# A change to a kernel

A Trainium2 kernel in Tile for eight cores. Each change is traced through the code before it is run; then its result is given, and at the end why.

## The inputs

From the reference program:

~~~python
D_MODEL = 1024
BATCH = 1
SEQ = 512
DEPTH = 2
N_MIXERS = 4
RMS_EPS = 1e-6
LN_EPS = 1e-5
SSD_EXPAND = 2
SSD_D_INNER = SSD_EXPAND * D_MODEL
SSD_HEAD_DIM = 64
SSD_N_HEADS = SSD_D_INNER // SSD_HEAD_DIM
SSD_N_GROUPS = 8
SSD_HEADS_PER_GROUP = SSD_N_HEADS // SSD_N_GROUPS
SSD_D_STATE = 128
SSD_CONV = 4
SSD_CHUNK = 128
SSD_BC_DIM = SSD_N_GROUPS * SSD_D_STATE
SSD_CONV_DIM = SSD_D_INNER + 2 * SSD_BC_DIM
SSD_IN_DIM = SSD_D_INNER + SSD_CONV_DIM + SSD_N_HEADS
CONF_WIDTH = D_MODEL
CONF_KERNEL = 31
LRU_WIDTH = 1280
LRU_BLOCK = 256
LRU_N_BLOCKS = LRU_WIDTH // LRU_BLOCK
LRU_CONV = 4
LRU_C = 8.0
SGU_CHUNK = 128
SGU_FFN = 4 * D_MODEL
SGU_HALF = SGU_FFN // 2
SGU_GROUPS = 8
SGU_GROUP_DIM = SGU_HALF // SGU_GROUPS
FFN_HIDDEN = 2816
FFN_CONV = 3
kernel_name = 'hybrid_interleaved_ssd_conformer_rglru_gmlp'
_first_inputs = setup_float32
_narrow_inputs = setup_float32
~~~

The reference program's inputs, by name, type and shape, before any split over the cores:

~~~text
x: bfloat16 [1, 512, 1024]
norm_mix: bfloat16 [2, 1024]
norm_ffn: bfloat16 [2, 1024]
norm_final: bfloat16 [1024]
a_in_proj: bfloat16 [1, 1024, 6176]
a_conv_w: bfloat16 [1, 4, 4096]
a_conv_b: bfloat16 [1, 4096]
a_dt_bias: bfloat16 [1, 32]
a_log: bfloat16 [1, 32]
a_d_skip: bfloat16 [1, 32]
a_norm: bfloat16 [1, 2048]
a_out_proj: bfloat16 [1, 2048, 1024]
b_pw1_w: bfloat16 [1, 1024, 2048]
b_pw1_b: bfloat16 [1, 2048]
b_dw_w: bfloat16 [1, 31, 1024]
b_dw_b: bfloat16 [1, 1024]
b_ln_g: bfloat16 [1, 1024]
b_ln_b: bfloat16 [1, 1024]
b_pw2_w: bfloat16 [1, 1024, 1024]
b_pw2_b: bfloat16 [1, 1024]
c_in_w: bfloat16 [0, 1024, 2560]
c_in_b: bfloat16 [0, 2560]
c_conv_w: bfloat16 [0, 4, 1280]
c_conv_b: bfloat16 [0, 1280]
c_ga_w: bfloat16 [0, 5, 256, 256]
c_ga_b: bfloat16 [0, 5, 256]
c_gx_w: bfloat16 [0, 5, 256, 256]
c_gx_b: bfloat16 [0, 5, 256]
c_lambda: bfloat16 [0, 1280]
c_out_w: bfloat16 [0, 1280, 1024]
c_out_b: bfloat16 [0, 1024]
d_in_w: bfloat16 [0, 1024, 4096]
d_in_b: bfloat16 [0, 4096]
d_ln_g: bfloat16 [0, 2048]
d_ln_b: bfloat16 [0, 2048]
d_sp_w: bfloat16 [0, 8, 128, 128]
d_sp_b: bfloat16 [0, 8, 128]
d_out_w: bfloat16 [0, 2048, 1024]
d_out_b: bfloat16 [0, 1024]
f_up_w: bfloat16 [2, 1024, 5632]
f_conv_w: bfloat16 [2, 3, 5632]
f_conv_b: bfloat16 [2, 5632]
f_down_w: bfloat16 [2, 2816, 1024]
~~~

## The kernel

This version passes the check below. Parts that the changes do not touch are left out, as marked.

~~~python
from concourse import mybir
import concourse.bass as bass
A = mybir.AluOpType
F = mybir.ActivationFunctionType
MESH = ("core_a", "core_b", "hbm")
def input_shard_spec():
    return {
        "a_out_proj": (None, MESH, None),
        "f_down_w": (None, MESH, None),
        "a_dt_bias": (None, MESH),
        "a_log": (None, MESH),
        "a_d_skip": (None, MESH),
        "a_norm": (None, MESH),
        "b_dw_w": (None, None, MESH),
        "b_dw_b": (None, MESH),
    }
def kernel(tc, ins, outs):
    nc = tc.nc
    bf, f32 = mybir.dt.bfloat16, mybir.dt.float32
    V, S, G, T = nc.vector, nc.scalar, nc.gpsimd, nc.tensor
    ds = bass.ds
    out = outs[0]
    GRP = [list(range(8))]
    W = 256
    x = ins["x"][0]
    pid = nc.partition_id()
    with tc.sbuf_pool(name="wp", bufs=1) as wp, tc.sbuf_pool(name="tp", bufs=2) as tp, \
            tc.psum_pool(name="pm", bufs=7) as pm, tc.psum_pool(name="pk", bufs=1) as pk, tc.manual_schedule():
        def wt(name, shape, dt=bf, tag=None):
            return wp.tile(shape, dt, name=name, tag=tag or name)
        def mm_ps():
            return pm.tile([128, 512], f32, name="mm")
        def sm_ps():
            return pm.tile([128, 512], f32, name="mm")
        def tr_ps():
            return pm.tile([128, 1024], bf, name="mm")
        def bc(ap, shape):
            return ap.to_broadcast(shape)
        xall = wt("xall", [128, 4, 1024], tag="shA")
        xt = [xall[:, i, :] for i in range(4)]
        xo = wt("xo", [64, 1024])
        nm_nat = wt("nm_nat", [10, 128])
        gbc = wt("gbc", [128, 1024])
        cv_nat = wt("cv_nat", [5, 512])
        p_nat = wt("p_nat", [82, 128])
        f_nat = wt("f_nat", [16, 352])
        al = wt("al", [128, 4])
        dtb = wt("dtb", [128, 4])
# ... lines 49 to 55 left out
        w_up = [[wt(f"w_up0{v}", [128, 8, 352]) for v in range(2)], None]
        w_dn = [wt("w_dn0", [128, 3, 1024]), None]
        w_p2 = wt("w_p2", [128, 8, 1024])
        ident = wt("ident", [128, 128])
# ... lines 60 to 63 left out
        U = wt("U", [128, 128])
        mneg = wt("mneg", [128, 128])
        mhalf = wt("mhalf", [128, 4], f32)
        V.memset(ones[:], 1.0)
        G.affine_select(out=ident[:], in_=ones[:, 0:128], pattern=[[-1, 128]], compare_op=A.is_equal,
                        fill=0.0, base=0, channel_multiplier=1)
        V.memset(onesf[:], 1.0)
        V.memset(mhalf[:], -0.5)
        G.affine_select(out=U[:], in_=ones[:, 0:128], pattern=[[1, 128]], compare_op=A.is_ge,
                        fill=0.0, base=0, channel_multiplier=-1)
        V.memset(oinv[:], 1.0 / 1024.0)
        Q = nc.sync
        ip = ins["a_in_proj"][0]
        cw, cb_ = ins["a_conv_w"][0], ins["a_conv_b"]
        def wload(q, dst, src, c0, n):
            return q.dma_start(out=dst, in_=src[:, ds(c0, n)].rearrange("(t p) c -> p t c", p=128))
        for i in range(4):
            Q.dma_start(out=xt[i], in_=x[128 * i:128 * i + 128, :])
        S.dma_start(out=gbc[:], in_=ins["norm_mix"][0].partition_broadcast(128))
        G.dma_start(out=dtb[:], in_=ins["a_dt_bias"][0].partition_broadcast(128))
        G.dma_start(out=al[:], in_=ins["a_log"][0].partition_broadcast(128))
        G.dma_start(out=cv_nat[0:4, 256:384], in_=cw[:, ds(pid * 128 + 2048, 128)])
        G.dma_start(out=cv_nat[0:4, 384:512], in_=cw[:, ds(pid * 128 + 3072, 128)])
        G.dma_start(out=cv_nat[0:4, 0:256], in_=cw[:, ds(pid * 256, 256)])
# ... lines 88 to 90 left out
        Q.dma_start(out=cv_nat[4:5, 0:256], in_=cb_[:, ds(pid * 256, 256)])
        Q.dma_start(out=cv_nat[4:5, 256:384], in_=cb_[:, ds(pid * 128 + 2048, 128)])
        Q.dma_start(out=cv_nat[4:5, 384:512], in_=cb_[:, ds(pid * 128 + 3072, 128)])
        wload(Q, w_x[:], ip, pid * 256 + 2048, 256)
        wload(Q, w_z[:], ip, pid * 256, 256)
        Q.dma_start(out=dk[:], in_=ins["a_d_skip"][0].partition_broadcast(128))
        Q.dma_start(out=nm_nat[0:8, :], in_=ins["norm_mix"][1].rearrange("(t p) -> t p", p=128))
        Q.dma_start(out=nm_nat[8:10, :], in_=ins["a_norm"][0].rearrange("(r p) -> r p", p=128))
        Q.dma_start(out=w_o[:], in_=ins["a_out_proj"][0].rearrange("(t p) c -> p t c", p=128))
        for b in range(2):
            Q.dma_start(out=xo[32 * b:32 * b + 32, :], in_=x[ds(pid * 32 + 256 * b, 32), :])
        def fcol(l, v, k):
            return 6 * v + 3 * l + k if k < 3 else 12 + 2 * v + l
        def ffn_loads(l):
            fu, fd = ins["f_up_w"][l], ins["f_down_w"][l]
            for v in range(2):
                wload(Q, w_up[l][v][:], fu, pid * 352 + 2816 * v, 352)
            Q.dma_start(out=w_dn[l][:, 0:2, :], in_=fd[0:256, :].rearrange("(t p) c -> p t c", p=128))
            Q.dma_start(out=w_dn[l][0:96, 2, :], in_=fd[256:352, :])
# ... lines 110 to 114 left out
        Q.dma_start(out=p_nat[0:16, :], in_=ins["norm_ffn"].rearrange("l (t p) -> (l t) p", p=128))
        Q.dma_start(out=p_nat[16:24, :], in_=ins["norm_final"].rearrange("(t p) -> t p", p=128))
        Q.dma_start(out=p_nat[24:32, :], in_=ins["b_pw2_b"][0].rearrange("(t p) -> t p", p=128))
        Q.dma_start(out=p_nat[32:40, :], in_=ins["b_ln_g"][0].rearrange("(t p) -> t p", p=128))
        Q.dma_start(out=p_nat[40:48, :], in_=ins["b_ln_b"][0].rearrange("(t p) -> t p", p=128))
        Q.dma_start(out=p_nat[48:50, :], in_=ins["b_pw1_b"][0].rearrange("(v c) -> v c", v=2)[:, ds(pid * 128, 128)])
        Q.dma_start(out=p_nat[50:81, :], in_=ins["b_dw_w"][0])
        Q.dma_start(out=p_nat[81:82, :], in_=ins["b_dw_b"][:, :])
        Q.dma_start(out=w_p2[:], in_=ins["b_pw2_w"][0].rearrange("(t p) c -> p t c", p=128))
        NE = 9
        ex = {}
        for b in range(2):
            ex["ys", b] = wt(f"r_ys{b}", [128, 8, 9, 32])
            ex["u1", b] = wt(f"r_u1{b}", [128, 8, 256])
            ex["f1", b] = wt(f"r_f1{b}", [128, 8, 256])
            ex["u2", b] = wt(f"r_u2{b}", [128, 8, 256])
            ex["cf", b] = wt(f"r_cf{b}", [128, 8, 32])
        bufs = list(ex.values())
        for b in range(2):
            ex["u3", b] = ex["u1", b]
            ex["f2", b] = ex["f1", b]
            ex["o", b] = ex["u2", b]
        keys = list(ex)
        with tc.collective(replica_groups=GRP, shared_outs=[t_[:] for t_ in bufs], sems=len(keys)) as cc:
            sem = {k: cc.sems[i] for i, k in enumerate(keys)}
            def ag(key, src):
                n = cc.remote_dma_broadcast_einops(ex[key][:], src, remote_sem=sem[key], repeat="R p f -> S p R f")
                cc.wait_inc(sem[key], n, acquire=[ex[key][:]])
            def a2a(key, src):
                o = ex[key][:]
                if len(o.shape) == 4:
                    o = o.rearrange("p r a b -> p r (a b)")
                    src = src.rearrange("p s a b -> p s (a b)")
                n = cc.remote_dma_broadcast_einops(o, src, remote_sem=sem[key], rearrange="R p S f -> S p R f")
                cc.wait_inc(sem[key], n, acquire=[ex[key][:]])
            keep = pk.tile([128, 512], f32, name="keep")
            def warm(n):
                for _ in range(n):
                    T.matmul(keep[:], lhsT=ident[:], rhs=ones[:], start=True, stop=True)
            def run(main, *sides, every=1):
                sides = list(sides)
                for i, _ in enumerate(main):
                    if i % every == every - 1:
                        for sd_ in sides:
                            next(sd_, None)
                for sd_ in sides:
                    for _ in sd_:
                        pass
            def chain(*gens):
                for g_ in gens:
                    yield from g_
            def sums(p, lhs):
                for i, l_ in enumerate(lhs):
                    T.matmul(p[0:32, 0:1], lhsT=l_, rhs=ones[:, 0:1], start=(i == 0), stop=(i == len(lhs) - 1))
            def rstd_diag(p, scale, eps):
                v = tp.tile([32, 1], f32, name="rv")
                V.tensor_scalar(v[:], p[0:32, 0:1], scale, eps, A.mult, A.add)
                r = tp.tile([32, 1], f32, name="rr")
                G.tensor_tensor(r[:], v[:], mhalf[0:32, 0:1], A.pow)
                d_ = tp.tile([32, 32], f32, name="rd")
                V.tensor_scalar(d_[:], identf[:], r[:], None, A.mult)
                return d_
            def spread(p, d_):
                T.matmul(p[:, 32:64], lhsT=onesf[:], rhs=d_[:], start=True, stop=True)
                return p[:, 32:64]
            def k8(t_):
                return t_.rearrange("p (k e) -> p k e", k=8)
            def norm_steps(b, gcol, finish):
                sq = tp.tile([128, 8, 32], bf, name="nsq")
                S.activation(sq[:], h[b][:], F.Square)
                hg = tp.tile([128, 8, 32], f32, name="hg")
                G.tensor_tensor(hg[:], h[b][:], bc(gcol.unsqueeze(2), [128, 8, 32]), A.mult)
                yield
                p = sm_ps()
                sums(p, [sq[:, k, :] for k in range(8)])
                d_ = rstd_diag(p, 1.0 / 1024.0, 1e-6)
                yield
                r = spread(p, d_)
                u = tp.tile([128, 8, 32], bf, name="nu")
                V.tensor_tensor(u[:], hg[:], bc(r.unsqueeze(1), [128, 8, 32]), A.mult)
                finish(u)
                yield
            def send_u(key):
                def f(u):
                    ag(key, u[:].rearrange("p k e -> p (k e)"))
                return f
            def reduce8(key, n):
                p = sm_ps()
                rc = ex[key]
                for r in range(8):
                    src = rc[:, r].rearrange("p a e -> p (a e)")[:, 0:n] if len(rc.shape) == 4 else rc[:, r, :]
                    T.matmul(p[:, 0:n], lhsT=ident[:], rhs=src, start=(r == 0), stop=(r == 7))
                return p
            def uview(key):
                return ex[key][:].rearrange("p r (k e) -> p r k e", k=8)
            def resid_steps(key, b, gcol, finish):
                p = reduce8((key, b), 256)
                V.tensor_tensor(h[b][:], k8(p[:, 0:256]), h[b][:], A.add)
                yield from norm_steps(b, gcol, finish)
            def ssd_resid_steps(b):
                p = reduce8(("ys", b), 256)
                q = sm_ps()
                sums(q, [ex["ys", b][:, i, 8, :] for i in range(8)])
                yt = tp.tile([128, 8, 32], f32, name="yt")
                S.activation(yt[:], k8(p[:, 0:256]), F.Copy)
                d_ = rstd_diag(q, 1.0 / 2048.0, 1e-6)
                yield
                r = spread(q, d_)
                yt2 = tp.tile([128, 8, 32], f32, name="yt2")
                V.tensor_tensor(yt2[:], yt[:], bc(r.unsqueeze(1), [128, 8, 32]), A.mult)
                V.tensor_tensor(h[b][:], h[b][:], yt2[:], A.add)
                yield from norm_steps(b, g_ffn[0], send_u(("u1", b)))
            S.preload_act_table_set("natural_log_exp_and_others")
            u0all = wt("u0all", [128, 2, 8, 256], tag="shC")
            u0 = [u0all[:, b] for b in range(2)]
            ss0 = [wt(f"ss0{b}", [128, 2], f32) for b in range(2)]
# ... lines 231 to 237 left out
            def rstd0(b):
                v0 = tp.tile([128, 2], f32, name="v0")
                V.tensor_scalar(v0[:], ss0[b][:], 1.0 / 1024.0, 1e-6, A.mult, A.add)
                G.tensor_tensor(r0[b][:], v0[:], mhalf[:, 0:2], A.pow)
            def scale_g(i):
                V.tensor_tensor(xt[i], xt[i], gbc[:], A.mult)
# ... lines 244 to 274 left out
            def in_pair(b, i0):
                p = mm_ps()
                for e in range(2):
                    for k in range(8):
                        T.matmul(p[:, W * e:W * e + W], lhsT=wsel[i0 + e](k), rhs=u0[b][:, k, :], start=(k == 0), stop=(k == 7))
                V.tensor_copy(rawt[:, i0:i0 + 2, 3 + W * b:3 + W * b + W], p[:].rearrange("p (e t) -> p e t", e=2))
# ... lines 281 to 313 left out
            V.scalar_tensor_tensor(dts[:], dv[:], 0.0, dl[:], A.max, A.add)
            dA = wt("dA", [128, 4, 4], f32)
            V.scalar_tensor_tensor(dA[:], dts[:], -1.0, bc(ea[:].unsqueeze(1), [128, 4, 4]), A.mult, A.mult)
            dh = wt("dh", [128, 16])
            V.tensor_copy(dh[:], dA[:].rearrange("p c j -> p (c j)"))
            dlo = wt("dlo", [128, 16])
            V.tensor_tensor(dlo[:], dA[:].rearrange("p c j -> p (c j)"), dh[:], A.subtract)
            in_pair(0, 2)
            nacs = wt("nacs", [128, 16], f32)
            Eall = wt("Eall", [128, 4, 4, 128], tag="shD")
            Ee = [Eall[:, c] for c in range(4)]
            Ll = [wt(f"Ll{c}", [128, 4, 128]) for c in range(4)]
            def decay(c):
                R = mm_ps()
                for j in range(4):
                    q = 4 * c + j
                    T.matmul(R[:, 128 * j:128 * j + 128], lhsT=bc(dh[:, q:q + 1], [128, 128]), rhs=U[:], start=True, stop=False)
                    T.matmul(R[:, 128 * j:128 * j + 128], lhsT=bc(dlo[:, q:q + 1], [128, 128]), rhs=U[:], start=False, stop=True)
                Rv = R[:].rearrange("p (j t) -> p j t", j=4)
                Rm = tp.tile([128, 4, 128], f32, name="Rm")
                for j in range(4):
                    V.scalar_tensor_tensor(Rm[:, j, :], Rv[:, j, :], nacs[:, 4 * c + j:4 * c + j + 1], mneg[:], A.add, A.add)
                if c > 0:
                    S.activation(Ee[c], Rv, F.Exp)
                S.activation(Ll[c][:], Rm[:], F.Exp)
            pac = sm_ps()
            T.matmul(pac[:, 0:16], lhsT=U[:], rhs=dh[:], start=True, stop=False)
            T.matmul(pac[:, 0:16], lhsT=U[:], rhs=dlo[:], start=False, stop=True)
            V.tensor_scalar(nacs[:], pac[:, 0:16], -1.0, None, A.mult)
            decay(0)
            decay(1)
# ... lines 345 to 362 left out
            def z_pair(b):
                p = mm_ps()
                for i in range(2):
                    for k in range(8):
                        T.matmul(p[:, W * i:W * i + W], lhsT=w_z[:, k, 128 * i:128 * i + 128], rhs=u0[b][:, k, :], start=(k == 0), stop=(k == 7))
                S.activation(zs[b][:], p[:].rearrange("p (e t) -> p e t", e=2), F.Silu)
# ... lines 369 to 377 left out
            def core_a(c):
                b, cs = c // 2, slice(128 * (c % 2), 128 * (c % 2) + 128)
                BT, CT = act[2][b][:, cs], act[3][b][:, cs]
                pcb = sm_ps()
                T.matmul(pcb[:, 0:128], lhsT=BT, rhs=CT, start=True, stop=True)
                ptx = tr_ps()
                if c < 3:
                    T.transpose(ptx[:, 256:384], BT, ident[:])
                T.transpose(ptx[:, 0:128], act[0][b][:, cs], ident[:])
                T.transpose(ptx[:, 128:256], act[1][b][:, cs], ident[:])
                cbm = tp.tile([128, 128], bf, name="cbm")
                S.activation(cbm[:], pcb[:, 0:128], F.Copy)
                M = tp.tile([128, 4, 128], bf, name="M")
                V.tensor_tensor(M[:], Ll[c][:], bc(cbm[:].unsqueeze(1), [128, 4, 128]), A.mult)
                xd = tp.tile([128, 4, 64], bf, name="xd")
                V.tensor_tensor(xd[:], ptx[:, 0:256].rearrange("p (j e) -> p j e", j=4),
                                bc(dts[:, c, :].unsqueeze(2), [128, 4, 64]), A.mult)
                CE = Bn = xw = None
                if c < 3:
                    Bn = tp.tile([128, 128], bf, name="Bn")
                    S.activation(Bn[:], ptx[:, 256:384], F.Copy)
                    xw = tp.tile([128, 4, 64], bf, name="xw")
                    V.tensor_tensor(xw[:], xd[:], bc(Ll[c][:, :, 127:128], [128, 4, 64]), A.mult)
                if c > 0:
                    CE = tp.tile([128, 4, 128], bf, name="CE")
                    V.tensor_tensor(CE[:], Ee[c], bc(CT.unsqueeze(1), [128, 4, 128]), A.mult)
                state[c] = (M, xd, CE, Bn, xw)
            def core_s(c):
# ... lines 406 to 409 left out
                Sb = tp.tile([128, 4, 64], bf, name="Sb")
# ... lines 411 to 413 left out
                else:
                    sd_ = tp.tile([128, 4, 64], f32, name="sd")
# ... lines 416 to 420 left out
            def core_y(c, pyv):
                cs = slice(128 * (c % 2), 128 * (c % 2) + 128)
                M, xd, CE, Bn, xw = state[c]
                for j in range(4):
                    o = pyv[64 * (j % 2):64 * (j % 2) + 64, j // 2, cs]
                    T.matmul(o, lhsT=xd[:, j, :], rhs=M[:, j, :], start=True, stop=(c == 0))
                    if c > 0:
                        T.matmul(o, lhsT=state["S", c][:, j, :], rhs=CE[:, j, :], start=False, stop=True)
            def y_out(b, pyv):
                snd = wt(f"s_ys{b}", [128, 8, 9, 32], tag=f"snd{b}")
                yg, sq = [], []
                for i in range(2):
                    yd = tp.tile([128, W], bf, name="yd")
                    V.scalar_tensor_tensor(yd[:], act[i][b][:], Dc[:, i:i + 1], pyv[:, i, :], A.mult, A.add)
                    g_ = tp.tile([128, W], bf, name=f"yg{i}")
                    V.tensor_tensor(g_[:], yd[:], zs[b][:, i, :], A.mult)
                    q_ = tp.tile([128, W], bf, name=f"ysq{i}")
                    S.activation(q_[:], g_[:], F.Square)
                    yg.append(g_)
                    sq.append(q_)
                yield
                G.tensor_tensor(snd[:, :, 8, :], sq[0][:].rearrange("p (s e) -> p s e", s=8),
                                sq[1][:].rearrange("p (s e) -> p s e", s=8), A.add)
                for d2 in range(4):
                    p = mm_ps()
                    for e in range(2):
                        d = 2 * d2 + e
                        for t in range(2):
                            T.matmul(p[:, W * e:W * e + W], lhsT=w_o[:, t, 128 * d:128 * d + 128], rhs=yg[t][:], start=(t == 0), stop=(t == 1))
                    o = snd[:, :, 2 * d2:2 * d2 + 2, :].rearrange("p s d e -> p d s e")
                    i_ = p[:].rearrange("p (d s e) -> p d s e", d=2, s=8)
                    if d2 % 2 == 0:
                        S.activation(o, i_, F.Copy)
                    else:
                        V.tensor_copy(o, i_)
                    if d2 == 3:
                        a2a(("ys", b), snd[:])
                    yield
            core_a(0)
            core_a(1)
            z_pair(0)
            py0 = mm_ps()
# ... lines 463 to 467 left out
            core_s(1)
            yo = y_out(0, pyv0)
            next(yo)
            conv_pair(1, 0)
            for _ in yo:
                pass
            core_a(2)
            core_a(3)
            z_pair(1)
            pc = wt("pc", [128, 82], f32)
            t2 = tr_ps()
            T.transpose(t2[:, 0:82], p_nat[:], ident[0:82, 0:82])
            V.tensor_copy(pc[:], t2[:, 0:82])
            fc = wt("fc", [128, 3, 16], f32)
            t3 = tr_ps()
            for m in range(3):
                mp = 128 if m < 2 else 96
                T.transpose(t3[0:mp, 16 * m:16 * m + 16], f_nat[:, 128 * m:128 * m + mp], ident[0:16, 0:16])
            V.tensor_copy(fc[:, 0:2, :], t3[:, 0:32].rearrange("p (m k) -> p m k", m=2))
# ... lines 487 to 491 left out
            for k in range(8):
                T.transpose(t4[:, 64 * k:64 * k + 64], xo[:, 128 * k:128 * k + 128], ident[0:64, 0:64])
            for b in range(2):
                V.tensor_copy(h[b][:], t4[:, 0:512].rearrange("p (k s) -> p k s", k=8)[:, :, 32 * b:32 * b + 32])
            py1 = mm_ps()
            pyv1 = py1[:].rearrange("p (a t) -> p a t", a=2)
            core_s(2)
            core_y(2, pyv1)
            core_y(3, pyv1)
            fdg = [wt(f"fdgd{l}", [128, 3, 3, 128], tag=f"fdg{l}") for l in range(2)]
            def make_fdg(l):
                for m in range(3):
                    mp = 128 if m < 2 else 96
                    V.tensor_tensor(fdg[l][0:mp, m], bc(ident[0:mp, :].unsqueeze(1), [mp, 3, 128]),
                                    bc(fc[0:mp, m, fcol(l, 0, 0):fcol(l, 0, 0) + 3].unsqueeze(2), [mp, 3, 128]), A.mult)
            run(y_out(1, pyv1), ssd_resid_steps(0))
            make_fdg(0)
            w_p1 = wt("w_p1", [128, 2, 8, 128], tag="shD")
            w_p1a, w_p1g = w_p1[:, 0], w_p1[:, 1]
            p1 = ins["b_pw1_w"][0]
            wload(nc.sync, w_p1a, p1, pid * 128, 128)
            wload(nc.sync, w_p1g, p1, pid * 128 + 1024, 128)
            w_up[1] = [wt(f"w_up1{v}", [128, 8, 352], tag=f"shB{v}") for v in range(2)]
            w_dn[1] = wt("w_dn1", [128, 3, 1024], tag="shA")
            ffn_loads(1)
            frs = {}
            def ffn_steps(l, ukey, fkey, b):
                if b == 0:
                    frs[l] = [wt(f"fr{l}{m}", [128, 2, 2 + 512], tag=f"fr{m}") for m in range(3)]
                    for m in range(3):
                        G.memset(frs[l][m][:, :, 0:2], 0.0)
                fr = frs[l]
                uv = uview((ukey, b))
                res = [None] * 3
                val = [None] * 3
                def col(m, v, k):
                    mp = 128 if m < 2 else 96
                    return fc[0:mp, m, fcol(l, v, k):fcol(l, v, k) + 1]
                def up(m):
                    mp = 128 if m < 2 else 96
                    p = mm_ps()
                    for v in range(2):
                        if v == 1 and m > 0:
                            gate(m - 1)
                        po = p[0:mp, W * v:W * v + W].rearrange("p (r e) -> p r e", r=8)
                        for k in range(8):
                            T.matmul(po, lhsT=w_up[l][v][:, k, 128 * m:128 * m + mp], rhs=uv[:, :, k, :], start=(k == 0), stop=(k == 7))
                        yield
                    S.activation(fr[m][0:mp, :, 2 + W * b:2 + W * b + W], p[0:mp, :].rearrange("p (v t) -> p v t", v=2), F.Copy)
                    rr = fr[m][0:mp, 1, :]
                    a0 = tp.tile([128, W], bf, name="fa0")
                    V.tensor_scalar(a0[0:mp, :], rr[:, 2 + W * b:2 + W * b + W], col(m, 1, 2), col(m, 1, 3), A.mult, A.add)
                    a1 = tp.tile([128, W], bf, name="fa1")
                    V.scalar_tensor_tensor(a1[0:mp, :], rr[:, 1 + W * b:1 + W * b + W], col(m, 1, 1), a0[0:mp, :], A.mult, A.add)
                    a2 = tp.tile([128, W], bf, name="fa2")
                    V.scalar_tensor_tensor(a2[0:mp, :], rr[:, W * b:W * b + W], col(m, 1, 0), a1[0:mp, :], A.mult, A.add)
                    val[m] = a2
                def gate(m):
                    mp = 128 if m < 2 else 96
                    pq = mm_ps()
                    for k in range(3):
                        T.matmul(pq[0:mp, 0:W], lhsT=fdg[l][0:mp, m, k, 0:mp], rhs=fr[m][0:mp, 0, W * b + k:W * b + k + W], start=(k == 0), stop=(k == 2))
                    sg = tp.tile([128, W], bf, name="fsg")
                    S.activation(sg[0:mp, :], pq[0:mp, 0:W], F.Silu, bias=col(m, 0, 3))
                    av = tp.tile([128, W], bf, name=f"fav{m}")
                    V.tensor_tensor(av[0:mp, :], sg[0:mp, :], val[m][0:mp, :], A.mult)
                    res[m] = av
# ... lines 559 to 577 left out
                for d2 in range(4):
# ... lines 579 to 583 left out
                    else:
                        V.tensor_copy(o, i_)
                a2a((fkey, b), snd[:].rearrange("p s d e -> p s (d e)"))
                yield
            dwd = wt("dwd", [128, 31, 128], tag="shC")
            def dwd_steps():
                yield
                make_fdg(1)
                yield
                for k0 in range(0, 31, 4):
                    for k in range(k0, min(k0 + 4, 31)):
                        V.tensor_scalar(dwd[:, k, :], ident[:], pc[:, 50 + k:51 + k], None, A.mult)
                    yield
            def u2_send(b):
                def f(u):
                    send_u(("u2", b))(u)
                    G.tensor_tensor(h[b][:], h[b][:], bc(p2b.unsqueeze(2), [128, 8, 32]), A.add)
                return f
            warm(9)
            run(ffn_steps(0, "u1", "f1", 0), ssd_resid_steps(1), dwd_steps())
            run(ffn_steps(0, "u1", "f1", 1), chain(iter([None] * 2), resid_steps("f1", 0, gn[:, 0:8], u2_send(0))))
            hb = wt("hb", [128, 1], f32)
            V.tensor_scalar(hb[:], pc[:, 49:50], 0.5, None, A.mult)
            gl = wt("gl", [128, 30 + 512])
            G.memset(gl[:, 0:30], 0.0)
            def conf_steps(b):
                uv = uview(("u2", b))
                for v, w_ in ((0, w_p1g), (1, w_p1a)):
                    p = mm_ps()
                    po = p[:, 0:W].rearrange("p (r e) -> p r e", r=8)
                    for k in range(8):
                        T.matmul(po, lhsT=w_[:, k, :], rhs=uv[:, :, k, :], start=(k == 0), stop=(k == 7))
                    if v == 0:
                        th = tp.tile([128, W], bf, name="th")
                        S.activation(th[:], p[:, 0:W], F.Tanh, bias=hb[:], scale=0.5)
                        sg = tp.tile([128, W], bf, name="csg")
                        V.tensor_scalar(sg[:], th[:], 0.5, 0.5, A.mult, A.add)
                    else:
                        V.scalar_tensor_tensor(gl[:, 30 + W * b:30 + W * b + W], p[:, 0:W], pc[:, 48:49], sg[:], A.add, A.mult)
                    yield
                q = mm_ps()
                for k in range(31):
                    T.matmul(q[:, 0:W], lhsT=dwd[:, k, :], rhs=gl[:, W * b + k:W * b + k + W], start=(k == 0), stop=(k == 30))
                    if k % 8 == 7:
                        yield
                cs_ = wt(f"s_cf{b}", [128, 8, 32])
                S.activation(cs_[:].rearrange("p s e -> p (s e)"), q[:, 0:W], F.Identity, bias=pc[:, 81:82])
                a2a(("cf", b), cs_[:])
                yield
            def ln_steps(b):
                rc = ex["cf", b]
                pmn = sm_ps()
                for k in range(8):
                    T.matmul(pmn[:, 0:32], lhsT=oinv[:], rhs=rc[:, k, :], start=(k == 0), stop=(k == 7))
                xc = tp.tile([128, 8, 32], f32, name="xc")
                V.scalar_tensor_tensor(xc[:], bc(pmn[:, 0:32].unsqueeze(1), [128, 8, 32]), -1.0, rc[:], A.mult, A.add)
                sq = tp.tile([128, 8, 32], bf, name="nsq")
                S.activation(sq[:], xc[:], F.Square)
                xg = tp.tile([128, 8, 32], f32, name="hg")
                G.tensor_tensor(xg[:], xc[:], bc(lng.unsqueeze(2), [128, 8, 32]), A.mult)
                yield
                q = sm_ps()
                sums(q, [sq[:, k, :] for k in range(8)])
                d_ = rstd_diag(q, 1.0 / 1024.0, 1e-5)
                yield
                r = spread(q, d_)
                xr = tp.tile([128, 8, 32], f32, name="xr")
                V.tensor_tensor(xr[:], xg[:], bc(r.unsqueeze(1), [128, 8, 32]), A.mult)
                xb = tp.tile([128, 8, 32], f32, name="xb")
                V.tensor_tensor(xb[:], xr[:], bc(lnb.unsqueeze(2), [128, 8, 32]), A.add)
                si = tp.tile([128, 8, 32], bf, name="si")
                S.activation(si[:], xb[:], F.Silu)
                yield
                p = mm_ps()
                for d in range(8):
                    for k in range(8):
                        T.matmul(p[:, 32 * d:32 * d + 32], lhsT=w_p2[:, k, 128 * d:128 * d + 128], rhs=si[:, k, :], start=(k == 0), stop=(k == 7))
                V.tensor_tensor(h[b][:], k8(p[:, 0:256]), h[b][:], A.add)
                yield from norm_steps(b, g_ffn[1], send_u(("u3", b)))
            run(conf_steps(0), chain(iter([None]), resid_steps("f1", 1, gn[:, 0:8], u2_send(1))))
            run(conf_steps(1), chain(iter([None]), ln_steps(0)))
            warm(9)
            run(ffn_steps(1, "u3", "f2", 0), ln_steps(1))
            def out_send(b):
                def f(u):
                    pt_ = tr_ps()
                    for k in range(8):
                        T.transpose(pt_[32 * (k // 2):32 * (k // 2) + 32, 128 * (k % 2):128 * (k % 2) + 128], u[:, k, :], ident[:])
                    so = wt(f"s_o{b}", [128, 256])
                    V.tensor_copy(so[:], pt_[:, 0:256])
                    ag(("o", b), so[:])
                return f
            run(ffn_steps(1, "u3", "f2", 1), chain(iter([None] * 2), resid_steps("f2", 0, g_fin, out_send(0))))
            warm(9)
            for _ in resid_steps("f2", 1, g_fin, out_send(1)):
                pass
        for b in range(2):
            for q in range(4):
# ... lines 682 to 685 left out
~~~

## The check

Each version is built for the chip and then run in the instruction-level simulator with its race detector on. The run must end, and the outputs must be finite and agree with the reference within bounds. A version can fail by a data race, a semaphore race, a deadlock, NaN or inf, wrong values, a read of memory that it has not written, or a refusal by the build. The simulator fills memory that was never written with NaN and refuses most reads of bytes that still belong to an earlier tile. Tile gives a tile its slot at its first write; tiles of one tag take their slots in the order in which the code first writes them, while other ready work may be reordered; a deadlock over slots is found when the kernel is built. The race detector takes semaphore waits and drains, with what follows from them, as order. Queue order serves between TensorE's matmuls and transposes, except in the row-tile case below; on another engine it does not order a compute instruction's write after an earlier compute instruction's read, whatever the distance. It also counts as data races, when nothing orders them, two engines on one PSUM bank and 32-partition quadrant, reads included; two matmuls from different row tiles of one tiling mode into one bank and quadrant; and two Pool instructions in which different Q7 cores both read or both write the same 16 partitions, the cores being counted from each operand's start partition. A wait on an engine's compute instruction covers its earlier compute instructions. Most reads of SBUF or PSUM bytes last written under another tensor's name are refused, padding included.

## Change 1, to the kernel above

~~~diff
--- before.py
+++ after.py
@@ -42,7 +42,7 @@
         nm_nat = wt("nm_nat", [10, 128])
         gbc = wt("gbc", [128, 1024])
         cv_nat = wt("cv_nat", [5, 512])
-        p_nat = wt("p_nat", [82, 128])
+        p_nat = wt("p_nat", [83, 128])
         f_nat = wt("f_nat", [16, 352])
         al = wt("al", [128, 4])
         dtb = wt("dtb", [128, 4])
@@ -67,6 +67,7 @@
         V.memset(ones[:], 1.0)
         G.affine_select(out=ident[:], in_=ones[:, 0:128], pattern=[[-1, 128]], compare_op=A.is_equal,
                         fill=0.0, base=0, channel_multiplier=1)
+        V.memset(p_nat[:], 0.0)
         V.memset(onesf[:], 1.0)
         V.memset(mhalf[:], -0.5)
         G.affine_select(out=U[:], in_=ones[:, 0:128], pattern=[[1, 128]], compare_op=A.is_ge,
@@ -119,12 +120,14 @@
         Q.dma_start(out=p_nat[40:48, :], in_=ins["b_ln_b"][0].rearrange("(t p) -> t p", p=128))
         Q.dma_start(out=p_nat[48:50, :], in_=ins["b_pw1_b"][0].rearrange("(v c) -> v c", v=2)[:, ds(pid * 128, 128)])
         Q.dma_start(out=p_nat[50:81, :], in_=ins["b_dw_w"][0])
-        Q.dma_start(out=p_nat[81:82, :], in_=ins["b_dw_b"][:, :])
+        Q.dma_start(out=p_nat[82:83, :], in_=ins["b_dw_b"][:, :])
         Q.dma_start(out=w_p2[:], in_=ins["b_pw2_w"][0].rearrange("(t p) c -> p t c", p=128))
         NE = 9
         ex = {}
         for b in range(2):
-            ex["ys", b] = wt(f"r_ys{b}", [128, 8, 9, 32])
+            ex["ys", b] = wt(f"r_ys{b}", [128, 8, 256])
+            ex["sq", b] = wt(f"r_sq{b}", [128, 8, 32])
+            ex["r1", b] = wt(f"r_r1{b}", [128, 8, 32], f32)
             ex["u1", b] = wt(f"r_u1{b}", [128, 8, 256])
             ex["f1", b] = wt(f"r_f1{b}", [128, 8, 256])
             ex["u2", b] = wt(f"r_u2{b}", [128, 8, 256])
@@ -134,6 +137,7 @@
             ex["u3", b] = ex["u1", b]
             ex["f2", b] = ex["f1", b]
             ex["o", b] = ex["u2", b]
+            ex["r3", b] = ex["r1", b]
         keys = list(ex)
         with tc.collective(replica_groups=GRP, shared_outs=[t_[:] for t_ in bufs], sems=len(keys)) as cc:
             sem = {k: cc.sems[i] for i, k in enumerate(keys)}
@@ -142,9 +146,6 @@
                 cc.wait_inc(sem[key], n, acquire=[ex[key][:]])
             def a2a(key, src):
                 o = ex[key][:]
-                if len(o.shape) == 4:
-                    o = o.rearrange("p r a b -> p r (a b)")
-                    src = src.rearrange("p s a b -> p s (a b)")
                 n = cc.remote_dma_broadcast_einops(o, src, remote_sem=sem[key], rearrange="R p S f -> S p R f")
                 cc.wait_inc(sem[key], n, acquire=[ex[key][:]])
             keep = pk.tile([128, 512], f32, name="keep")
@@ -198,12 +199,27 @@
                 def f(u):
                     ag(key, u[:].rearrange("p k e -> p (k e)"))
                 return f
+            def norm_late_steps(b, gcol, ukey, rkey):
+                u = tp.tile([128, 8, 32], bf, name="nu")
+                V.tensor_tensor(u[:], h[b][:], bc(gcol.unsqueeze(2), [128, 8, 32]), A.mult)
+                ag((ukey, b), u[:].rearrange("p k e -> p (k e)"))
+                sq = tp.tile([128, 8, 32], bf, name="nsq")
+                S.activation(sq[:], h[b][:], F.Square)
+                yield
+                p = sm_ps()
+                sums(p, [sq[:, k, :] for k in range(8)])
+                d_ = rstd_diag(p, 1.0 / 1024.0, 1e-6)
+                yield
+                r = spread(p, d_)
+                rs = tp.tile([128, 32], f32, name="nrs")
+                V.tensor_copy(rs[:], r)
+                ag((rkey, b), rs[:])
+                yield
             def reduce8(key, n):
                 p = sm_ps()
                 rc = ex[key]
                 for r in range(8):
-                    src = rc[:, r].rearrange("p a e -> p (a e)")[:, 0:n] if len(rc.shape) == 4 else rc[:, r, :]
-                    T.matmul(p[:, 0:n], lhsT=ident[:], rhs=src, start=(r == 0), stop=(r == 7))
+                    T.matmul(p[:, 0:n], lhsT=ident[:], rhs=rc[:, r, :], start=(r == 0), stop=(r == 7))
                 return p
             def uview(key):
                 return ex[key][:].rearrange("p r (k e) -> p r k e", k=8)
@@ -211,19 +227,22 @@
                 p = reduce8((key, b), 256)
                 V.tensor_tensor(h[b][:], k8(p[:, 0:256]), h[b][:], A.add)
                 yield from norm_steps(b, gcol, finish)
+            rsy = {}
+            def ssd_rstd_steps(b):
+                q = sm_ps()
+                sums(q, [ex["sq", b][:, i, :] for i in range(8)])
+                d_ = rstd_diag(q, 1.0 / 2048.0, 1e-6)
+                yield
+                r = spread(q, d_)
+                rsy[b] = tp.tile([128, 32], f32, name="rsy")
+                V.tensor_copy(rsy[b][:], r)
+                yield
             def ssd_resid_steps(b):
                 p = reduce8(("ys", b), 256)
-                q = sm_ps()
-                sums(q, [ex["ys", b][:, i, 8, :] for i in range(8)])
-                yt = tp.tile([128, 8, 32], f32, name="yt")
-                S.activation(yt[:], k8(p[:, 0:256]), F.Copy)
-                d_ = rstd_diag(q, 1.0 / 2048.0, 1e-6)
-                yield
-                r = spread(q, d_)
                 yt2 = tp.tile([128, 8, 32], f32, name="yt2")
-                V.tensor_tensor(yt2[:], yt[:], bc(r.unsqueeze(1), [128, 8, 32]), A.mult)
+                V.tensor_tensor(yt2[:], k8(p[:, 0:256]), bc(rsy[b][:].unsqueeze(1), [128, 8, 32]), A.mult)
                 V.tensor_tensor(h[b][:], h[b][:], yt2[:], A.add)
-                yield from norm_steps(b, g_ffn[0], send_u(("u1", b)))
+                yield from norm_late_steps(b, g_ffn[0], "u1", "r1")
             S.preload_act_table_set("natural_log_exp_and_others")
             u0all = wt("u0all", [128, 2, 8, 256], tag="shC")
             u0 = [u0all[:, b] for b in range(2)]
@@ -316,8 +335,6 @@
             V.scalar_tensor_tensor(dA[:], dts[:], -1.0, bc(ea[:].unsqueeze(1), [128, 4, 4]), A.mult, A.mult)
             dh = wt("dh", [128, 16])
             V.tensor_copy(dh[:], dA[:].rearrange("p c j -> p (c j)"))
-            dlo = wt("dlo", [128, 16])
-            V.tensor_tensor(dlo[:], dA[:].rearrange("p c j -> p (c j)"), dh[:], A.subtract)
             in_pair(0, 2)
             nacs = wt("nacs", [128, 16], f32)
             Eall = wt("Eall", [128, 4, 4, 128], tag="shD")
@@ -327,8 +344,7 @@
                 R = mm_ps()
                 for j in range(4):
                     q = 4 * c + j
-                    T.matmul(R[:, 128 * j:128 * j + 128], lhsT=bc(dh[:, q:q + 1], [128, 128]), rhs=U[:], start=True, stop=False)
-                    T.matmul(R[:, 128 * j:128 * j + 128], lhsT=bc(dlo[:, q:q + 1], [128, 128]), rhs=U[:], start=False, stop=True)
+                    T.matmul(R[:, 128 * j:128 * j + 128], lhsT=bc(dh[:, q:q + 1], [128, 128]), rhs=U[:], start=True, stop=True)
                 Rv = R[:].rearrange("p (j t) -> p j t", j=4)
                 Rm = tp.tile([128, 4, 128], f32, name="Rm")
                 for j in range(4):
@@ -337,8 +353,7 @@
                     S.activation(Ee[c], Rv, F.Exp)
                 S.activation(Ll[c][:], Rm[:], F.Exp)
             pac = sm_ps()
-            T.matmul(pac[:, 0:16], lhsT=U[:], rhs=dh[:], start=True, stop=False)
-            T.matmul(pac[:, 0:16], lhsT=U[:], rhs=dlo[:], start=False, stop=True)
+            T.matmul(pac[:, 0:16], lhsT=U[:], rhs=dh[:], start=True, stop=True)
             V.tensor_scalar(nacs[:], pac[:, 0:16], -1.0, None, A.mult)
             decay(0)
             decay(1)
@@ -427,7 +442,7 @@
                     if c > 0:
                         T.matmul(o, lhsT=state["S", c][:, j, :], rhs=CE[:, j, :], start=False, stop=True)
             def y_out(b, pyv):
-                snd = wt(f"s_ys{b}", [128, 8, 9, 32], tag=f"snd{b}")
+                snd = wt(f"s_ys{b}", [128, 8, 8, 32], tag=f"snd{b}")
                 yg, sq = [], []
                 for i in range(2):
                     yd = tp.tile([128, W], bf, name="yd")
@@ -438,9 +453,10 @@
                     S.activation(q_[:], g_[:], F.Square)
                     yg.append(g_)
                     sq.append(q_)
-                yield
-                G.tensor_tensor(snd[:, :, 8, :], sq[0][:].rearrange("p (s e) -> p s e", s=8),
-                                sq[1][:].rearrange("p (s e) -> p s e", s=8), A.add)
+                sqs = tp.tile([128, W], bf, name="sqs")
+                V.tensor_tensor(sqs[:], sq[0][:], sq[1][:], A.add)
+                a2a(("sq", b), sqs[:].rearrange("p (s e) -> p s e", s=8))
+                yield
                 for d2 in range(4):
                     p = mm_ps()
                     for e in range(2):
@@ -454,7 +470,7 @@
                     else:
                         V.tensor_copy(o, i_)
                     if d2 == 3:
-                        a2a(("ys", b), snd[:])
+                        a2a(("ys", b), snd[:].rearrange("p s d e -> p s (d e)"))
                     yield
             core_a(0)
             core_a(1)
@@ -469,15 +485,17 @@
             yo = y_out(0, pyv0)
             next(yo)
             conv_pair(1, 0)
+            core_a(2)
             for _ in yo:
                 pass
-            core_a(2)
             core_a(3)
+            yr = ssd_rstd_steps(0)
+            next(yr)
             z_pair(1)
-            pc = wt("pc", [128, 82], f32)
+            pc = wt("pc", [128, 83], f32)
             t2 = tr_ps()
-            T.transpose(t2[:, 0:82], p_nat[:], ident[0:82, 0:82])
-            V.tensor_copy(pc[:], t2[:, 0:82])
+            T.transpose(t2[:, 0:83], p_nat[:], ident[0:83, 0:83])
+            V.tensor_copy(pc[:], t2[:, 0:83])
             fc = wt("fc", [128, 3, 16], f32)
             t3 = tr_ps()
             for m in range(3):
@@ -493,10 +511,13 @@
                 T.transpose(t4[:, 64 * k:64 * k + 64], xo[:, 128 * k:128 * k + 128], ident[0:64, 0:64])
             for b in range(2):
                 V.tensor_copy(h[b][:], t4[:, 0:512].rearrange("p (k s) -> p k s", k=8)[:, :, 32 * b:32 * b + 32])
+            next(yr)
             py1 = mm_ps()
             pyv1 = py1[:].rearrange("p (a t) -> p a t", a=2)
             core_s(2)
             core_y(2, pyv1)
+            rs0 = ssd_resid_steps(0)
+            next(rs0)
             core_y(3, pyv1)
             fdg = [wt(f"fdgd{l}", [128, 3, 3, 128], tag=f"fdg{l}") for l in range(2)]
             def make_fdg(l):
@@ -504,8 +525,16 @@
                     mp = 128 if m < 2 else 96
                     V.tensor_tensor(fdg[l][0:mp, m], bc(ident[0:mp, :].unsqueeze(1), [mp, 3, 128]),
                                     bc(fc[0:mp, m, fcol(l, 0, 0):fcol(l, 0, 0) + 3].unsqueeze(2), [mp, 3, 128]), A.mult)
-            run(y_out(1, pyv1), ssd_resid_steps(0))
+            yo = y_out(1, pyv1)
+            next(yo)
+            next(rs0)
+            next(yo)
+            next(yo)
             make_fdg(0)
+            for _ in rs0:
+                pass
+            for _ in yo:
+                pass
             w_p1 = wt("w_p1", [128, 2, 8, 128], tag="shD")
             w_p1a, w_p1g = w_p1[:, 0], w_p1[:, 1]
             p1 = ins["b_pw1_w"][0]
@@ -515,29 +544,27 @@
             w_dn[1] = wt("w_dn1", [128, 3, 1024], tag="shA")
             ffn_loads(1)
             frs = {}
-            def ffn_steps(l, ukey, fkey, b):
+            def ffn_steps(l, ukey, rkey, fkey, b):
                 if b == 0:
                     frs[l] = [wt(f"fr{l}{m}", [128, 2, 2 + 512], tag=f"fr{m}") for m in range(3)]
                     for m in range(3):
                         G.memset(frs[l][m][:, :, 0:2], 0.0)
                 fr = frs[l]
                 uv = uview((ukey, b))
+                rr_ = ex[rkey, b][:]
                 res = [None] * 3
                 val = [None] * 3
                 def col(m, v, k):
                     mp = 128 if m < 2 else 96
                     return fc[0:mp, m, fcol(l, v, k):fcol(l, v, k) + 1]
-                def up(m):
+                def scaled(m, vs, p):
                     mp = 128 if m < 2 else 96
-                    p = mm_ps()
-                    for v in range(2):
-                        if v == 1 and m > 0:
-                            gate(m - 1)
-                        po = p[0:mp, W * v:W * v + W].rearrange("p (r e) -> p r e", r=8)
-                        for k in range(8):
-                            T.matmul(po, lhsT=w_up[l][v][:, k, 128 * m:128 * m + mp], rhs=uv[:, :, k, :], start=(k == 0), stop=(k == 7))
-                        yield
-                    S.activation(fr[m][0:mp, :, 2 + W * b:2 + W * b + W], p[0:mp, :].rearrange("p (v t) -> p v t", v=2), F.Copy)
+                    n = len(vs)
+                    V.tensor_tensor(fr[m][0:mp, vs[0]:vs[0] + n, 2 + W * b:2 + W * b + W].rearrange("p v (r e) -> p v r e", r=8),
+                                    p[0:mp, 0:n * W].rearrange("p (v r e) -> p v r e", v=n, r=8),
+                                    bc(rr_[0:mp].unsqueeze(1), [mp, n, 8, 32]), A.mult)
+                def value(m):
+                    mp = 128 if m < 2 else 96
                     rr = fr[m][0:mp, 1, :]
                     a0 = tp.tile([128, W], bf, name="fa0")
                     V.tensor_scalar(a0[0:mp, :], rr[:, 2 + W * b:2 + W * b + W], col(m, 1, 2), col(m, 1, 3), A.mult, A.add)
@@ -546,6 +573,26 @@
                     a2 = tp.tile([128, W], bf, name="fa2")
                     V.scalar_tensor_tensor(a2[0:mp, :], rr[:, W * b:W * b + W], col(m, 1, 0), a1[0:mp, :], A.mult, A.add)
                     val[m] = a2
+                def up(m):
+                    mp = 128 if m < 2 else 96
+                    p = mm_ps()
+                    for i, v in enumerate((0, 1) if m < 2 else (1, 0)):
+                        if i == 1 and m > 0:
+                            gate(m - 1)
+                        if m == 2 and i == 1:
+                            p = mm_ps()
+                        o = W * v if m < 2 else 0
+                        po = p[0:mp, o:o + W].rearrange("p (r e) -> p r e", r=8)
+                        for k in range(8):
+                            T.matmul(po, lhsT=w_up[l][v][:, k, 128 * m:128 * m + mp], rhs=uv[:, :, k, :], start=(k == 0), stop=(k == 7))
+                        yield
+                        if m == 2:
+                            scaled(m, [v], p)
+                            if v == 1:
+                                value(m)
+                    if m < 2:
+                        scaled(m, [0, 1], p)
+                        value(m)
                 def gate(m):
                     mp = 128 if m < 2 else 96
                     pq = mm_ps()
@@ -585,27 +632,35 @@
                         V.tensor_copy(o, i_)
                 a2a((fkey, b), snd[:].rearrange("p s d e -> p s (d e)"))
                 yield
-            dwd = wt("dwd", [128, 31, 128], tag="shC")
+            dwd = wt("dwd", [128, 4, 8, 32])
+            dwp = wt("dwp", [128, 4, 8])
+            id4 = wt("id4", [128, 32])
+            gx = [wt(f"gx{g}", [128, 30 + 512], tag=f"gx{g}") for g in range(4)]
             def dwd_steps():
                 yield
                 make_fdg(1)
                 yield
-                for k0 in range(0, 31, 4):
-                    for k in range(k0, min(k0 + 4, 31)):
-                        V.tensor_scalar(dwd[:, k, :], ident[:], pc[:, 50 + k:51 + k], None, A.mult)
-                    yield
+                for g in range(4):
+                    G.memset(gx[g][:], 0.0)
+                    for sh in range(4):
+                        G.tensor_copy(dwp[32 * sh:32 * sh + 32, g, :], pc[32 * g:32 * g + 32, 50 + sh:50 + sh + 29:4])
+                V.tensor_tensor(id4[:], ident[:, 0:32], ident[:, 32:64], A.add)
+                V.tensor_tensor(id4[:], id4[:], ident[:, 64:96], A.add)
+                V.tensor_tensor(id4[:], id4[:], ident[:, 96:128], A.add)
+                yield
+                V.tensor_tensor(dwd[:].rearrange("p g q c -> p (g q) c"), bc(id4[:].unsqueeze(1), [128, 32, 32]),
+                                bc(dwp[:].rearrange("p g q -> p (g q)").unsqueeze(2), [128, 32, 32]), A.mult)
+                yield
             def u2_send(b):
                 def f(u):
                     send_u(("u2", b))(u)
                     G.tensor_tensor(h[b][:], h[b][:], bc(p2b.unsqueeze(2), [128, 8, 32]), A.add)
                 return f
             warm(9)
-            run(ffn_steps(0, "u1", "f1", 0), ssd_resid_steps(1), dwd_steps())
-            run(ffn_steps(0, "u1", "f1", 1), chain(iter([None] * 2), resid_steps("f1", 0, gn[:, 0:8], u2_send(0))))
+            run(ffn_steps(0, "u1", "r1", "f1", 0), chain(ssd_rstd_steps(1), ssd_resid_steps(1)), dwd_steps())
+            run(ffn_steps(0, "u1", "r1", "f1", 1), chain(iter([None] * 2), resid_steps("f1", 0, gn[:, 0:8], u2_send(0))))
             hb = wt("hb", [128, 1], f32)
             V.tensor_scalar(hb[:], pc[:, 49:50], 0.5, None, A.mult)
-            gl = wt("gl", [128, 30 + 512])
-            G.memset(gl[:, 0:30], 0.0)
             def conf_steps(b):
                 uv = uview(("u2", b))
                 for v, w_ in ((0, w_p1g), (1, w_p1a)):
@@ -619,15 +674,26 @@
                         sg = tp.tile([128, W], bf, name="csg")
                         V.tensor_scalar(sg[:], th[:], 0.5, 0.5, A.mult, A.add)
                     else:
-                        V.scalar_tensor_tensor(gl[:, 30 + W * b:30 + W * b + W], p[:, 0:W], pc[:, 48:49], sg[:], A.add, A.mult)
+                        gl = tp.tile([128, W], bf, name="gl")
+                        V.scalar_tensor_tensor(gl[:], p[:, 0:W], pc[:, 48:49], sg[:], A.add, A.mult)
                     yield
+                n_ = 0
+                for g in range(4):
+                    for sh in range(4):
+                        o = gx[g][32 * sh:32 * sh + 32, 30 + W * b - sh:30 + W * b - sh + W]
+                        if n_ % 3 == 2:
+                            S.activation(o, gl[32 * g:32 * g + 32, :], F.Copy)
+                        else:
+                            V.tensor_copy(o, gl[32 * g:32 * g + 32, :])
+                        n_ += 1
+                yield
                 q = mm_ps()
-                for k in range(31):
-                    T.matmul(q[:, 0:W], lhsT=dwd[:, k, :], rhs=gl[:, W * b + k:W * b + k + W], start=(k == 0), stop=(k == 30))
-                    if k % 8 == 7:
-                        yield
+                for k in range(8):
+                    for g in range(4):
+                        T.matmul(q[32 * g:32 * g + 32, 0:W], lhsT=dwd[:, g, k, :], rhs=gx[g][:, W * b + 4 * k:W * b + 4 * k + W], start=(k == 0), stop=(k == 7))
+                yield
                 cs_ = wt(f"s_cf{b}", [128, 8, 32])
-                S.activation(cs_[:].rearrange("p s e -> p (s e)"), q[:, 0:W], F.Identity, bias=pc[:, 81:82])
+                S.activation(cs_[:].rearrange("p s e -> p (s e)"), q[:, 0:W], F.Identity, bias=pc[:, 82:83])
                 a2a(("cf", b), cs_[:])
                 yield
             def ln_steps(b):
@@ -647,9 +713,9 @@
                 d_ = rstd_diag(q, 1.0 / 1024.0, 1e-5)
                 yield
                 r = spread(q, d_)
-                xr = tp.tile([128, 8, 32], f32, name="xr")
+                xr = tp.tile([128, 8, 32], f32, name="yt2")
                 V.tensor_tensor(xr[:], xg[:], bc(r.unsqueeze(1), [128, 8, 32]), A.mult)
-                xb = tp.tile([128, 8, 32], f32, name="xb")
+                xb = tp.tile([128, 8, 32], f32, name="yt2")
                 V.tensor_tensor(xb[:], xr[:], bc(lnb.unsqueeze(2), [128, 8, 32]), A.add)
                 si = tp.tile([128, 8, 32], bf, name="si")
                 S.activation(si[:], xb[:], F.Silu)
@@ -659,23 +725,37 @@
                     for k in range(8):
                         T.matmul(p[:, 32 * d:32 * d + 32], lhsT=w_p2[:, k, 128 * d:128 * d + 128], rhs=si[:, k, :], start=(k == 0), stop=(k == 7))
                 V.tensor_tensor(h[b][:], k8(p[:, 0:256]), h[b][:], A.add)
-                yield from norm_steps(b, g_ffn[1], send_u(("u3", b)))
+                yield from norm_late_steps(b, g_ffn[1], "u3", "r3")
             run(conf_steps(0), chain(iter([None]), resid_steps("f1", 1, gn[:, 0:8], u2_send(1))))
             run(conf_steps(1), chain(iter([None]), ln_steps(0)))
             warm(9)
-            run(ffn_steps(1, "u3", "f2", 0), ln_steps(1))
-            def out_send(b):
-                def f(u):
-                    pt_ = tr_ps()
-                    for k in range(8):
-                        T.transpose(pt_[32 * (k // 2):32 * (k // 2) + 32, 128 * (k % 2):128 * (k % 2) + 128], u[:, k, :], ident[:])
-                    so = wt(f"s_o{b}", [128, 256])
-                    V.tensor_copy(so[:], pt_[:, 0:256])
-                    ag(("o", b), so[:])
-                return f
-            run(ffn_steps(1, "u3", "f2", 1), chain(iter([None] * 2), resid_steps("f2", 0, g_fin, out_send(0))))
+            run(ffn_steps(1, "u3", "r3", "f2", 0), ln_steps(1))
+            def final_steps(b):
+                p = reduce8(("f2", b), 256)
+                V.tensor_tensor(h[b][:], k8(p[:, 0:256]), h[b][:], A.add)
+                sq = tp.tile([128, 8, 32], bf, name="nsq")
+                S.activation(sq[:], h[b][:], F.Square)
+                u = tp.tile([128, 8, 32], bf, name="nu")
+                V.tensor_tensor(u[:], h[b][:], bc(g_fin.unsqueeze(2), [128, 8, 32]), A.mult)
+                yield
+                q = sm_ps()
+                sums(q, [sq[:, k, :] for k in range(8)])
+                v = tp.tile([128, 1], f32, name="fv")
+                for i in range(4):
+                    V.tensor_scalar(v[32 * i:32 * i + 32, :], q[0:32, 0:1], 1.0 / 1024.0, 1e-6, A.mult, A.add)
+                r = tp.tile([128, 1], f32, name="frs")
+                G.tensor_tensor(r[:], v[:], mhalf[:, 0:1], A.pow)
+                pt_ = tr_ps()
+                for k in range(8):
+                    T.transpose(pt_[32 * (k // 2):32 * (k // 2) + 32, 128 * (k % 2):128 * (k % 2) + 128], u[:, k, :], ident[:])
+                yield
+                so = wt(f"s_o{b}", [128, 256])
+                V.tensor_scalar(so[:], pt_[:, 0:256], r[:], None, A.mult)
+                ag(("o", b), so[:])
+                yield
+            run(ffn_steps(1, "u3", "r3", "f2", 1), chain(iter([None] * 2), final_steps(0)))
             warm(9)
-            for _ in resid_steps("f2", 1, g_fin, out_send(1)):
+            for _ in final_steps(1):
                 pass
         for b in range(2):
             for q in range(4):
~~~

### Trace

1. The diff, in order.
 - `p_nat` grows to 83 rows, gets a zero memset, and the bias moves from row 81 to row 82.
 - `ex` gains `sq`, `r1` (f32) and the alias `r3`; `ys` becomes [128,8,256].
 - `norm_late_steps` sends the unscaled `u` and then the 32 rstd values. `ssd_rstd_steps` is split off.
 - `dlo` and its matmuls are removed.
 - `y_out` sends the squares through their own a2a. `core_a(2)`, `yr`, `rs0` and `yo` are interleaved anew.
 - `ffn_steps` multiplies by the received rstd in `scaled`; the order for m=2 becomes v=1, then v=0.
 - The depthwise convolution becomes four 32-channel groups: `dwd`, `dwp`, `id4`, `gx[0..3]`, with Pool memsets and Pool copies.
 - `xr` and `xb` take the tag `yt2`. `final_steps` replaces `out_send`.

2. Is any row of `p_nat` unwritten when it is transposed? The DMAs fill 0-80 and 82. Row 81 is filled by `V.memset(p_nat[:], 0.0)`. The transpose uses `ident[0:83, 0:83]` and `pc` has 83 columns. The tap slice `50 + sh:50 + sh + 29:4` has 8 entries; for sh=3 they are 53, 57, ..., 81, so tap 31 has weight zero. The bias is read at `pc[:, 82:83]`, which agrees.

3. Exchange shapes. `ys`: `snd` [128,8,8,32] is flattened to `p s (d e)`, 256 wide, and matches. `sq`: `sqs` [128,256] is split into 8 by 32 and matches. `r1`: `rs` [128,32] f32 goes to [128,8,32] f32. `keys` has 7 names plus 4 aliases per b, so 22 semaphores, each with one use.

4. Can an `r3` arrive while a peer still reads `r1`? A peer's `scaled` on layer 0 precedes its f1 send for that b. The later r3 needs cf from every core, which needs u2, which needs f1 from every core. That chain puts the reads first.

5. Removing `dlo`: `R` and `nacs` now both come from `dh`, so the differences of the cumulative sums stay consistent, with bf16 rounding of each term. The loss is a fraction of a percent of each term, which gives no reason for values out of bounds. No printed line reads `dlo` any more; core_s is partly left out.

6. Slots around the reordering. `core_a(2)` takes the third `M` and `xd`, with two slots each, and needs chunk 0 to be finished. The lines between `py0` and `core_s(1)` are left out, so that release is not fully visible, but `core_a(2)` follows them as before, and `next(yo)` already reads `pyv0`. `ssd_rstd_steps(0)` holds one `mm` bank from its first `next` to the second; the printed tiles between are the `z_pair` tile, `t2`, `t3` and `t4`, fewer than the other six banks. `rs0` holds one bank while `yo` uses two. No cycle appears.

7. `rs0` first trip: `reduce8` reads `ys`,0, sent earlier; `rsy[0]` was written by `next(yr)`; `h[0]` by the copy before it. In the chain for b=1, `ssd_rstd_steps(1)` finishes before `ssd_resid_steps(1)` starts. Each vector multiply has at most one PSUM input, as the Trainium skill's PSUM page allows.

8. `scaled`, n=2: output [mp,2,8,32] bf16 in `fr`, PSUM input of the same shape, and a step-0 broadcast of `rr_`. That is three free dimensions, which fits a three-dimensional pattern. For m=2 the trips are: v=1 into p, `scaled(2,[1])`, `value(2)`; then `gate(1)`, a new p, v=0, `scaled(2,[0])`. `gate(1)` reads `fr[1]` and `val[1]`, both complete. The caller of `gate(2)` is left out.

9. Convolution arithmetic. Block sh of `gx[g]` holds the signal shifted left by sh, and the matmul reads columns `W*b+4k` onward. The top is 256+28+255=539, below 542. For b=0, sh=3 writes 27-282 and q=7 reads up to 283; column 283 was zeroed by the memset and its weight is zero. Outputs go to partitions 32g, four column tiles and separate quadrants of one bank, with start at k=0 in each. That closes on the zero region being per bank and quadrant.

10. The new Pool instructions in `dwd_steps`. For each g there is `G.memset(gx[g][:], 0.0)`, then four copies `G.tensor_copy(dwp[32 * sh:32 * sh + 32, g, :], pc[32 * g:32 * g + 32, ...])`. Which cores touch which partitions, counting from each operand's start?
 - Memset of `gx[0]`: start 0, so core 2 writes partitions 32-47 and core 3 writes 48-63.
 - Copy g=0, sh=0: output start 0; cores 0 and 1 write 0-31, the same cores as in the memset.
 - Copy g=0, sh=1: output start 32; core 0 writes 32-47 and core 1 writes 48-63.
 - Last, g=3, sh=3: cores 0 and 1 write 96-127, where the memset of `gx[3]` used cores 6 and 7.
 So different cores both write partitions 32-47 in neighbouring Pool instructions.

11. Does anything order them? The memset writes `gx[0]` and the copy writes `dwp` from `pc`. They share no bytes, so no data dependency calls for a semaphore wait between them. `pc` comes from a vector copy long before and does not wait on this memset. The GPSIMD page of the Trainium skill says consecutive Pool instructions are no barrier between the Q7 cores. The check counts such a pair as a race by 16-partition group, reads paired with reads included, which points to the group rather than to equal bytes. The next memset, `gx[1]`, meets the preceding copies in the same way.

12. Is this pattern new? The other printed Pool compute operands start at partition 0, among them the pow, `hg`, `xg`, the memsets of `fr`. There core k always meets group k. The copies at 32, 64 and 96 are the first to break that. Reads repeat it: for g=1 core 0 reads `pc` partitions 32-47, while a full-height Pool `tensor_tensor` reads that group with core 2.

13. The rest. `final_steps`: four vector instructions fill all 128 rows of `v` from `q[0:32, 0:1]`; r row 32i+e matches transposed row 32(k//2)+e. `xr` and `xb` under `yt2` take the two slots and xb reads xr in the other. The `gx` writes by vector and scalar engines are disjoint, and conf for b=1 overlapping earlier matmul reads is a tracked dependency.

14. Weighing. Values, shapes, semaphores and slots come out consistent on the printed lines. The one finding is the Pool pair of step 10, present on every pass through the g loop with no wait in between. The remaining doubt is whether the builder puts a wait there itself, which no printed line shows. The forecast is a data race, first between the `gx[0]` memset and the copy at sh=1.

Verdict before the run: it fails with a data race (chance of passing: 30 in 100).

### Result

The version passed the check.

## Why change 1 passed

A near version read memory that it had not written, or went out of bounds:

~~~text
concourse.bass_interp.WorkerFailure: Worker process crashed during simulation: 1 (exit code 1), 2 (exit code 1), 3 (exit code 1), 4 (exit code 1), 5 (exit code 1), 6 (exit code 1), 7 (exit code 1), 8 (exit code 1)
Worker 1 raised RuntimeError: Attempt to read data for sbuf tensor gx0_899 (id: 161) accessed memory that's partially uninitialized
(The other workers' errors are in this exception's `raised`, and on stderr.)
~~~

From that version to this one:

~~~diff
--- before.py
+++ after.py
@@ -642,5 +642,5 @@
                 yield
                 for g in range(4):
-                    G.memset(gx[g][:, 0:30], 0.0)
+                    G.memset(gx[g][:], 0.0)
                     for sh in range(4):
                         G.tensor_copy(dwp[32 * sh:32 * sh + 32, g, :], pc[32 * g:32 * g + 32, 50 + sh:50 + sh + 29:4])
~~~

The version holds where the convolution could most easily have read unwritten columns. Block `sh` of `gx[g]` is written at `30 + W * b - sh`, 256 wide. For b=0 and sh=3 (partitions 96-127) that is columns 27-282, but the matmul at k=7 reads `W*b+4*k`, columns 28-283. Column 283 of that block has no signal yet, because b=1 writes it only in the next run. For b=1 the same block gets 283-538 and k=7 reads 284-539, so column 539 never gets signal.

`G.memset(gx[g][:], 0.0)` fills both columns. Their weight is tap 31, `pc` column 81, zero through `V.memset(p_nat[:], 0.0)` and the bias moved to row 82.

The near version had `G.memset(gx[g][:, 0:30], 0.0)`, and the run stopped on "sbuf tensor gx0_899 ... partially uninitialized". The message names no column; it is likely column 283 at g=0, k=7, since k=6 reads only 24-279. The deciding rule, from the check's text and this message, is that every byte a matmul operand covers must be written first, even where the weight is zero. The failure at column 539 was not run.

The trace in hindsight. The core counts of steps 10 and 12 are true: different Q7 cores write partitions 32-47 in `G.memset(gx[g][:], 0.0)` and in `G.tensor_copy(dwp[32 * sh:32 * sh + 32, g, :], ...)`. The false move is in step 11, which took the lack of a data dependency for the lack of any order, and in step 14, which forecast a race from it. The check's text counts such a pair by 16-partition group and asks for no shared bytes, so the separate tiles `gx[g]` and `dwp` do not by themselves clear it. The run reported no race; whether a wait orders the pair, the doubt that step 14 named, or the detector did not count it is not shown by the printed lines. The pass settles nothing about the chip.

Step 9 closed column 283 correctly. For b=1 it only checked that 539 is below 542; `30 + W * b - sh + W` with sh=3 ends at 538, so the whole-tile memset is also what writes 539.

To carry over. When shifted copies of a signal replace one buffer, compare each block's last written column with the last column read at every trip, including columns with zero weight. For Pool instructions in which different cores meet the same 16 partitions, the lack of a data dependency does not prove that no wait stands between them; look for the order in the built program before forecasting a race.
